# A change to a kernel

A Trainium2 kernel in Tile for eight cores. Each change is traced through the code before it is run; then its result is given, and at the end why.

## The inputs

From the reference program:

~~~python
D_MODEL = 1024
BATCH = 1
SEQ = 512
DEPTH = 2
GRID_W = 64
CTX_LEN = 256
EPS = 1e-6
CONV_DIM = 512
CONV_K = 31
MLSTM_HEADS = 4
MLSTM_DIM = 1024
MLSTM_HEAD_DIM = MLSTM_DIM // MLSTM_HEADS
MLSTM_CHUNK = 64
M_INIT = -1e30
ATTN_HEADS = 8
ATTN_KV_HEADS = 2
ATTN_GROUP = ATTN_HEADS // ATTN_KV_HEADS
ATTN_HEAD_DIM = 64
ATTN_DIM = ATTN_HEADS * ATTN_HEAD_DIM
KV_DIM = ATTN_KV_HEADS * ATTN_HEAD_DIM
Q_BLOCK = 128
ROPE_THETA = 10000.0
D_FF = 2816
FFN_CONV_K = 3
N_BRANCH = 3
IN_SIZES = (2 * CONV_DIM, 3 * MLSTM_DIM, MLSTM_DIM, 4 * MLSTM_HEADS, ATTN_DIM, KV_DIM, KV_DIM, N_BRANCH * D_MODEL)
N_IN = sum(IN_SIZES)
kernel_name = "hybrid_conv_mlstm_gqa_prefix_dit_block"
_drawn_inputs = setup_float32
def setup_float32(seed: int = 0) -> dict:
    key = jax.random.key(0)
    ks = jax.random.split(key, 32)
    f32 = jnp.float32
    D = D_MODEL
    L = DEPTH
    def nrm(i, shape, scale):
        return jax.random.normal(ks[i], shape, f32) * scale
    fb = jnp.linspace(3.0, 6.0, MLSTM_HEADS, dtype=f32)
    zh = jnp.zeros((MLSTM_HEADS,), f32)
    gate_base = jnp.concatenate([zh, fb, zh, fb])
    return {
        "x": nrm(0, (BATCH, SEQ, D), 1.0),
        "c": nrm(1, (BATCH, D), 1.0),
        "ctx": nrm(2, (BATCH, CTX_LEN, D), 1.0),
        "c_ctx": nrm(3, (D,), 1.0),
        "ada_w": nrm(4, (L, D, 6 * D), 0.5 * D ** -0.5),
        "ada_b": nrm(5, (L, 6 * D), 0.02),
        "norm1_w": 1.0 + nrm(6, (L, D), 0.02),
        "norm2_w": 1.0 + nrm(7, (L, D), 0.02),
        "w_in": nrm(8, (L, D, N_IN), D ** -0.5),
        "branch_gate_b": nrm(9, (L, N_BRANCH * D), 0.02),
        "conv_dw_w": nrm(10, (L, CONV_K, CONV_DIM), CONV_K ** -0.5),
        "conv_dw_b": nrm(11, (L, CONV_DIM), 0.02),
        "conv_ln_w": 1.0 + nrm(12, (L, CONV_DIM), 0.02),
        "conv_ln_b": nrm(13, (L, CONV_DIM), 0.02),
        "w_conv_out": nrm(14, (L, CONV_DIM, D), CONV_DIM ** -0.5),
        "mlstm_gate_b": gate_base + nrm(15, (L, 4 * MLSTM_HEADS), 0.1),
        "mlstm_norm_w": 1.0 + nrm(16, (L, MLSTM_DIM), 0.02),
        "w_mlstm_out": nrm(17, (L, MLSTM_DIM, D), MLSTM_DIM ** -0.5),
        "q_norm_w": 1.0 + nrm(18, (L, ATTN_HEAD_DIM), 0.02),
        "k_norm_w": 1.0 + nrm(19, (L, ATTN_HEAD_DIM), 0.02),
        "w_attn_out": nrm(20, (L, ATTN_DIM, D), ATTN_DIM ** -0.5),
        "w_out": nrm(21, (L, D, D), D ** -0.5),
        "ffn_w_up": nrm(22, (L, D, 2 * D_FF), D ** -0.5),
        "ffn_conv_w": nrm(23, (L, FFN_CONV_K, 2 * D_FF), FFN_CONV_K ** -0.5),
        "ffn_conv_b": nrm(24, (L, 2 * D_FF), 0.02),
        "ffn_w_down": nrm(25, (L, D_FF, D), D_FF ** -0.5),
    }
def setup_float32(seed=0):
    import zlib
    import numpy as np
    out = dict(_drawn_inputs(seed))
    spreads = {}
    factors = {'norm1_w': 7.08,
     'norm2_w': 6.32,
     'branch_gate_b': 8.0,
     'conv_dw_b': 8.0,
     'conv_ln_w': 8.0,
     'conv_ln_b': 8.0,
     'mlstm_norm_w': 8.0,
     'q_norm_w': 8.0,
     'k_norm_w': 8.0,
     'ffn_conv_b': 6.809}
    for name, (base, spread) in spreads.items():
        noise = np.random.default_rng([zlib.crc32(name.encode()), seed]).standard_normal(out[name].shape)
        drawn = base * np.exp(spread * noise) if base else spread * noise
        out[name] = jnp.asarray(drawn.astype(out[name].dtype))
    for name, factor in factors.items():
        out[name] = (out[name] * factor).astype(out[name].dtype)
    return out
def setup_inputs():
    return {k: jnp.asarray(v).astype(jnp.bfloat16) for k, v in setup_float32(0).items()}
~~~

## The kernel

This version passes the check below. Parts that the changes do not touch are left out, as marked.

~~~python
import numpy as np
import ml_dtypes
import concourse.bass as bass
from concourse import mybir
BF = mybir.dt.bfloat16
H = mybir.dt.float16
F32 = mybir.dt.float32
ACTF = mybir.ActivationFunctionType
ALU = mybir.AluOpType
AXX = mybir.AxisListType.X
RG = [list(range(8))]
ALL8 = ("core_a", "core_b", "hbm")
EPS = 1e-6
P = 128
BIG = 1e30
A_N1, A_N2, A_ADAB, A_C, A_CC, A_QK = 0, 8, 16, 22, 30, 38
NA = 39
R_BGB, R_LNW, R_LNB, R_CDB, R_QK, R_FW, R_FB, R_DW, R_MN = 0, 3, 7, 11, 12, 13, 31, 37, 68
NB = 69
C_Q, C_K, C_V, C_AV, C_G, C_AQ, C_AK, C_CA, C_CG, C_MO, C_BG = (
    0, 256, 512, 640, 704, 720, 784, 848, 912, 976, 1104)
NWI = 1488
def input_shard_spec():
    return {
        "x": (None, ALL8, None),
        "ctx": (None, ALL8, None),
        "ada_w": (None, None, ALL8),
        "ada_b": (None, ALL8),
        "conv_dw_w": (None, None, ALL8),
        "conv_dw_b": (None, ALL8),
    }
def _constants():
# ... lines 33 to 38 left out
    row = np.repeat(np.arange(8, dtype=np.float32), 64)
    col = np.tile(np.arange(64, dtype=np.float32), 8)
    inv = (10000.0 ** (-np.arange(16, dtype=np.float32) / 16)).astype(np.float32)
    ang = np.concatenate([row[:, None] * inv, col[:, None] * inv], axis=-1)
    cos = np.tile(np.cos(ang).T, (4, 1)).astype(np.float32)
    sin = np.tile(np.sin(ang).T, (4, 1)).astype(np.float32)
# ... lines 45 to 62 left out
def kernel(tc, ins, outs):
    nc = tc.nc
    V, G, T = nc.vector, nc.gpsimd, nc.tensor
# ... lines 66 to 73 left out
    with es:
        es.enter_context(nc.allow_low_precision(reason="16-bit stages feeding 16-bit matmuls"))
        cp = es.enter_context(tc.sbuf_pool(name="const", bufs=1))
        wp = es.enter_context(tc.sbuf_pool(name="weights", bufs=1))
        ap_ = es.enter_context(tc.sbuf_pool(name="acts", bufs=1))
# ... lines 79 to 82 left out
        def pa(name="pa"):
            return psA.tile([P, 512], F32, name=name, tag="A")
        def pb(name="pb"):
            return psB.tile([P, 512], F32, name=name, tag="B")
        def pm(name="pm"):
            return psM.tile([P, 512], F32, name=name, tag="M")
        def bcast(ap, axis, n):
            a = ap.unsqueeze(axis)
            shp = list(a.shape)
            shp[axis] = n
            return a.broadcast_to(shp)
        def v8(ap, n):
            return ap.rearrange("p (r t) -> p r t", t=n)
        nosync = mybir.DependencyInfo(mybir.DependencyClass.NoSync, mybir.DependencyReason.DATA)
        class Act:
            load, phase = None, []
            def _do(self, i):
                if self.load is not None:
                    tc.add_manual_dep(i.ins, self.load.ins.name, nosync, reason="table order")
                self.phase.append(i)
                return i
            def table(self, name):
                i = nc.scalar.preload_act_table_set(name)
                for j in self.phase:
                    tc.add_manual_dep(i.ins, j.ins.name, nosync, reason="table order")
                self.load, self.phase = i, []
            def activation(self, out, in_, func, **k):
                i = nc.scalar.activation(out, in_, func, **k)
                return self._do(i) if func in (ACTF.Exp, ACTF.Ln, ACTF.Tanh, ACTF.Silu) else i
            def copy(self, *a, **k):
                return nc.scalar.copy(*a, **k)
        S = Act()
        def set_log():
            S.table("natural_log_exp_and_others")
        def set_exp():
            S.table("exp_and_others")
        def set_silu():
            S.table("silu_and_others")
        def after(first, then):
            tc.add_manual_dep(then.ins, first.ins.name,
                              mybir.DependencyInfo(mybir.DependencyClass.Sync, mybir.DependencyReason.DATA),
                              reason="keep weight loads out of the exchange")
        class Queue:
            last = None
            def dma_start(self, **k):
                i = nc.sync.dma_start(**k)
                if self.last is not None:
                    tc.add_manual_dep(i.ins, self.last.ins.name, nosync, reason="load order")
                self.last = i
                return i
        SP = Queue()
        wib = {}
        wa, va, vb, wi, wg16, wca, wml, wo, wu, wd = {}, {}, {}, {}, {}, {}, {}, {}, {}, {}
        def load_ada(l):
            wa[l] = wp.tile([P, 8, 768], BF, name=f"wa{l}", tag=("X0", "wu")[l])
            SP.dma_start(out=wa[l][:], in_=ins["ada_w"][l].rearrange("(k p) n -> p k n", p=P))
        def load_va(l, part):
            if part == 0:
                va[l] = cp.tile([NA, P], BF, name=f"va{l}")
                V.memset(va[l][:], 0.0)
                rows = [(A_C, 8, ins["c"][0]), (A_CC, 8, ins["c_ctx"])] if l == 0 else []
            else:
                rows = [(A_ADAB, 6, ins["ada_b"][l]), (A_N1, 8, ins["norm1_w"][l]), (A_N2, 8, ins["norm2_w"][l])]
                for j, nm_ in ((0, "q_norm_w"), (64, "k_norm_w")):
                    SP.dma_start(out=va[l][A_QK:A_QK + 1, j:j + 64], in_=ins[nm_][l:l + 1, :])
            for r, n, src in rows:
                SP.dma_start(out=va[l][r:r + n, :], in_=src.rearrange("(r n) -> r n", n=P))
        def load_vb(l, part):
            t = vb[l]
            def ld(r, n, src, w=P):
                SP.dma_start(out=t[r:r + n, 0:w], in_=src)
# ... lines 154 to 162 left out
        def load_vb2(l, ld):
            for h in range(2):
                for b in range(3):
                    w = P if b < 2 else 96
                    o = h * 2816 + b * P
                    ld(R_FW + (h * 3 + b) * 3, 3, ins["ffn_conv_w"][l][:, bass.ds(pid * 352 + o, w)], w)
                o = h * 2816
                ld(R_FB + h * 3, 2, ins["ffn_conv_b"][l][bass.ds(pid * 352 + o, 256)].rearrange("(r n) -> r n", n=P))
                ld(R_FB + h * 3 + 2, 1, ins["ffn_conv_b"][l:l + 1, bass.ds(pid * 352 + o + 256, 96)], 96)
        def win_piece(l, t, c0, n, off):
            return SP.dma_start(out=t[:, :, c0:c0 + n],
                                in_=ins["w_in"][l][:, bass.ds(off, n)].rearrange("(k p) n -> p k n", p=P))
        def load_win(l):
            t = wp.tile([P, 8, C_MO], BF, name=f"wi{l}", tag="wi")
            wi[l] = t
            def ld(c0, n, off):
                return win_piece(l, t, c0, n, off)
# ... lines 180 to 183 left out
            g = wp.tile([P, 8, 16], BF, name=f"wg{l}", tag="wg")
# ... lines 185 to 193 left out
        def load_wib(l):
            t = wp.tile([P, 8, 512], BF, name=f"wib{l}", tag="wib")
            wib[l] = t
            first = win_piece(l, t, 0, 128, pid * 128 + 4096)
            for i in range(3):
                win_piece(l, t, 128 * (i + 1), 128, pid * 128 + (5904 + 1024 * i))
            return first
        def load_wca(l):
            wca[l] = wp.tile([P, 8, 1024], BF, name=f"wca{l}", tag="X0")
            d = SP.dma_start(out=wca[l][:, 0:4], in_=ins["w_attn_out"][l].rearrange("(k p) n -> p k n", p=P))
            SP.dma_start(out=wca[l][:, 4:8], in_=ins["w_conv_out"][l].rearrange("(k p) n -> p k n", p=P))
            return d
        def load_wml(l):
            wml[l] = wp.tile([P, 8, 1024], BF, name=f"wml{l}", tag="X1")
            return SP.dma_start(out=wml[l][:], in_=ins["w_mlstm_out"][l].rearrange("(k p) n -> p k n", p=P))
        def load_wo(l):
            wo[l] = wp.tile([P, 8, 1024], BF, name=f"wo{l}", tag="X2")
            return SP.dma_start(out=wo[l][:], in_=ins["w_out"][l].rearrange("(k p) n -> p k n", p=P))
        def load_ffn(l):
            wu[l] = wp.tile([P, 8, 704], BF, name=f"wu{l}", tag="wu")
            for h in range(2):
                d = SP.dma_start(out=wu[l][:, :, 352 * h:352 * h + 352],
                                 in_=ins["ffn_w_up"][l][:, bass.ds(pid * 352 + 2816 * h, 352)].rearrange("(k p) n -> p k n", p=P))
            wd[l] = wp.tile([P, 3, 1024], BF, name=f"wd{l}", tag="wd")
            SP.dma_start(out=wd[l][:, 0:2, :],
                         in_=ins["ffn_w_down"][l][bass.ds(pid * 352, 256), :].rearrange("(k p) n -> p k n", p=P))
            SP.dma_start(out=wd[l][0:96, 2, :], in_=ins["ffn_w_down"][l][bass.ds(pid * 352 + 256, 96), :])
            return d
        cb = cp.tile([P, 576], BF, name="cb")
        cf = cp.tile([P, 640], F32, name="cf")
        cs16 = cp.tile([P, 1024], H, name="cs16")
        xn = ap_.tile([96, 1024], BF, name="xn", tag="rs")
        sel = cp.tile([P, 4], F32, name="sel")
        gb16 = cp.tile([P, 2, 16], BF, name="gb16")
        for l in range(2):
            vb[l] = cp.tile([P, P], BF, name=f"vb{l}")
# ... lines 230 to 238 left out
        SP.dma_start(out=sel[:], in_=d_sel[bass.ds(pid * P, P), :])
        gbf = ins["mlstm_gate_b"].rearrange("l n -> (l n)").unsqueeze(0).broadcast_to([P, 32])
        SP.dma_start(out=gb16[:].rearrange("p l n -> p (l n)"), in_=gbf)
        win0 = load_win(0)
# ... lines 243 to 245 left out
        ident, eye2, rot, bones, ones = (cb[:, 0:128], cb[:, 128:192], cb[:, 192:320], cb[:, 320:448], cb[:, 448:576])
        identf, tri, msk = cf[:, 0:128], (cf[:, 128:256], cf[:, 256:384]), (cf[:, 384:512], cf[:, 512:640])
        cosT, sinT = cs16[:, 0:512], cs16[:, 512:1024]
        eps = cp.tile([P, 1], F32, name="eps")
        V.memset(eps[:], EPS)
        onesf = cp.tile([P, P], F32, name="onesf")
        V.memset(onesf[:], 1.0)
        zero6 = cp.tile([P, 6], F32, name="zero6")
        V.memset(zero6[:], 0.0)
        st = cp.tile([P, 6, 64], F32, name="st")
        G.memset(st[:], 0.0)
        mr = cp.tile([64, 768], F32, name="mr")
        G.memset(mr[:], 0.0)
        NU = 416
        ub = cp.tile([P, NU], H, name="ub")
        G.memset(ub[:], 0.0)
        avt = cp.tile([P, 6, 66], H, name="avt")
        G.memset(avt[:], 1.0)
        vv = cp.tile([P, 6, 130], H, name="vv")
        G.memset(vv[:], 1.0)
        identh = cp.tile([P, P], H, name="identh")
        V.tensor_copy(identh[:], ident)
        kta = cp.tile([P, 768], H, name="kta")
        G.memset(kta[:], 1.0)
        qta = cp.tile([P, 768], H, name="qta")
        warm = cp.tile([P, 6], F32, name="warm")
        G.partition_broadcast(warm[:], zero6[0:1, :])
        xt = cp.tile([P, 8, 96], F32, name="xt")
        pst = psA.tile([P, 8, 96], BF, name="pst", tag="A")
        for k in range(8):
            T.transpose(pst[:, k, :], xn[0:96, k * P:(k + 1) * P], ident[0:96, 0:96])
        V.tensor_copy(xt[:], pst[:])
        vta, vt, wdg, mods, A1, A2, gbs = {}, {}, {}, {}, {}, {}, {}
        def rsqrt_act(out, in_, scale):
            S.activation(out, in_, ACTF.Ln, bias=eps[0:in_.shape[0], :], scale=scale)
            S.activation(out, out, ACTF.Exp, scale=-0.5)
        def prep_va(l, anchor=None):
            n = NA
            ps = psA.tile([P, P], BF, name="psva", tag="A")
            i = T.transpose(ps[:, 0:n], va[l][0:n, :], ident[0:n, 0:n])
            if anchor is not None:
                tc.add_manual_dep(i.ins, anchor.ins.name, nosync, reason="not before")
            vta[l] = cp.tile([P, NA], F32, name=f"vta{l}")
            V.tensor_copy(vta[l][:, 0:n], ps[:, 0:n])
            V.tensor_scalar(vta[l][0:64, A_QK:A_QK + 1], vta[l][0:64, A_QK:A_QK + 1], 0.125, None, ALU.mult)
        def prep_vb(l, anchor):
            ps = psA.tile([P, P], BF, name="psvb", tag="A")
            i = T.transpose(ps[:], vb[l][:], ident)
            tc.add_manual_dep(i.ins, anchor.ins.name, nosync, reason="not before")
            t = cp.tile([P, P], F32, name=f"vt{l}")
            vt[l] = t
            V.tensor_copy(t[:], ps[:])
            V.tensor_scalar(t[:, R_BGB:R_BGB + 3], t[:, R_BGB:R_BGB + 3], 0.5, None, ALU.mult)
            V.tensor_scalar(t[:, R_MN:R_MN + 1], t[:, R_MN:R_MN + 1], 0.5, None, ALU.mult)
            w2 = cp.tile([P, 17, 2], BF, name=f"w2{l}")
            V.memset(w2[:], 0.0)
            for p, q, a, n, tap in ((0, 0, 1, 15, 1), (0, 1, 1, 16, 0), (1, 0, 0, 16, 0), (1, 1, 1, 15, 1)):
                V.tensor_scalar(w2[64 * p:64 * p + 64, a:a + n, q], t[0:64, R_DW + tap:R_DW + tap + 2 * n - 1:2], 0.5, None,
                                ALU.mult)
            wdg[l] = cp.tile([P, 34, 64], BF, name=f"wdg{l}", tag="wdg")
            V.tensor_tensor(wdg[l][:], bcast(eye2, 1, 34), bcast(w2[:].rearrange("p s q -> p (s q)"), 2, 64), ALU.mult)
        def prep_gates(l):
            tmp = rp.tile([P, 8, 4, 4], F32, name="gtmp", tag="w512", bufs=2)
            V.tensor_tensor(tmp[:].rearrange("p k a h -> p (k a) h"),
                            wg16[l][:].rearrange("p k (a h) -> p (k a) h", h=4),
                            bcast(sel[:], 1, 32), ALU.mult)
            V.tensor_reduce(wi[l][:, :, C_G:C_G + 4], tmp[:], AXX, ALU.add)
            tmp2 = rp.tile([P, 4, 4], F32, name="gtmp2")
            V.tensor_tensor(tmp2[:], gb16[:, l].rearrange("p (a h) -> p a h", h=4), bcast(sel[:], 1, 4), ALU.mult)
            gbs[l] = cp.tile([P, 4], F32, name=f"gbs{l}")
            V.tensor_reduce(gbs[l][:], tmp2[:], AXX, ALU.add)
        def exchange(out, in_, stream=None, **kw):
            with tc.collective(replica_groups=RG, shared_outs=[out], sems=1, stream=stream) as cc:
                (recv,) = cc.sems
                inc = cc.remote_dma_broadcast_einops(out, in_, remote_sem=recv, **kw)
                cc.wait_inc(recv, inc, acquire=[out])
        silu = cp.tile([P, 8, 4], H, name="silu")
        def prep_silu():
            cT = vta[0][:, A_C:A_C + 16].rearrange("p (v k) -> p k v", v=2)
            ce = cp.tile([P, 8, 2], F32, name="ce")
            V.tensor_scalar(ce[:], cT, -80.0, None, ALU.max)
            S.activation(ce[:], ce[:], ACTF.Exp, scale=-1.0)
            V.tensor_scalar(ce[:], ce[:], 1.0, None, ALU.add)
            V.reciprocal(ce[:], ce[:])
            V.tensor_tensor(ce[:], cT, ce[:], ALU.mult)
            V.tensor_copy(silu[:, :, 0:2], ce[:])
            V.tensor_tensor(silu[:, :, 2:4], ce[:], silu[:, :, 0:2], ALU.subtract)
        def ada(l):
            ps = pa("psada")
            for i in range(6):
                for k in range(8):
                    T.matmul(ps[:, 4 * i:4 * i + 4], wa[l][:, k, i * P:(i + 1) * P], silu[:, k, :],
                             start=(k == 0), stop=(k == 7))
            ms = cp.tile([P, 6, 2], F32, name=f"ms{l}")
            p3 = ps[:, 0:24].rearrange("p (i v) -> p i v", v=4)
            V.tensor_tensor(ms[:], p3[:, :, 2:4], bcast(vta[l][:, A_ADAB:A_ADAB + 6], 2, 2), ALU.add)
            done = V.tensor_tensor(ms[:], ms[:], p3[:, :, 0:2], ALU.add)
            gm = cp.tile([P, 8, 12], F32, name=f"gm{l}")
            exchange(gm[:], ms[:].rearrange("p i v -> p (i v)"), stream="m", repeat="R p f -> S p R f")
            return gm, done
        def prep_mods(l, gm):
            m = gm[:].rearrange("p r w -> p (r w)").rearrange("p (c k v) -> p c k v", c=6, k=8)
            mods[l] = m
            for D, c, r in ((A1, 1, A_N1), (A2, 4, A_N2)):
                D[l] = cp.tile([P, 8, 2], F32, name=f"A{c}{l}")
                V.scalar_tensor_tensor(D[l][:], m[:, c], 1.0, bcast(vta[l][:, r:r + 8], 2, 2), ALU.add, ALU.mult)
        def norm_gather(l, which, t0, late_mod=False):
# ... lines 353 to 355 left out
            g = ap_.tile([P, 8, 8, Tn], H, name=f"G{which}{l}", tag="g")
            sq = rp.tile([P, 8, 96], BF, name="sq", tag="b96", bufs=3)
# ... lines 358 to 363 left out
            r = rp.tile([P, 96], F32, name="rn")
            rsqrt_act(r[:, 0:Tn], ps[:, 0:Tn], 1.0 / 1024)
            xa = ap_.tile([P, 8, 96], F32, name=f"xa{which}{l}", tag="rs")
# ... lines 367 to 373 left out
            hs_ = rp.tile([P, 8, Tn], H, name=f"hs{Tn}", tag="b96", bufs=3)
# ... lines 375 to 384 left out
        g_first, done = norm_gather(0, 1, 0, True)
# ... lines 386 to 394 left out
        def layer(l, g):
# ... lines 396 to 399 left out
            W = wi[l]
            glt = ap_.tile([P, 8, 768], H, name=f"gl{l}", tag="gl")
# ... lines 402 to 409 left out
            pmm = [None]
            def proj(c0, n, do_c=True, px_=pa, pc_=pa):
                Wt = W
                if c0 >= C_MO:
# ... lines 414 to 423 left out
            rx = ap_.tile([P, 8, 6, Tn], H, name=f"rx{l}", tag="q23")
# ... lines 425 to 429 left out
            for ps, o, n, *_ in segs:
                e = rp.tile([P, 512], H, name="ce_", tag="b512", bufs=6)
                S.activation(e[0:64, 0:n], ps[64:128, 0:n], ACTF.Tanh, scale=0.5)
                for p in range(2):
                    V.scalar_tensor_tensor(ub[64 * p:64 * p + 64, o:o + n // 2], e[0:64, p:n:2], 1.0, ps[0:64, p:n:2],
                                           ALU.add, ALU.mult)
            prep_gates(l)
            gt = ap_.tile([P, 6, 4], F32, name=f"gt{l}", tag="gt")
            for pr in range(3):
                ps = pa("psvg")
                for j in range(2):
                    b = pr * 2 + j
                    for k in range(8):
                        T.matmul(ps[:, 196 * j:196 * j + 196], gl[k][:, b * P:(b + 1) * P], W[:, k, C_V:C_V + 196], start=(k == 0), stop=(k == 7))
                p3 = ps[:, 0:392].rearrange("p (j c) -> p j c", j=2)
                V.tensor_tensor(gt[:, 2 * pr:2 * pr + 2, :], p3[:, :, 192:196], bcast(gbs[l][:], 1, 2), ALU.add)
                S.copy(vv[:, 2 * pr:2 * pr + 2, 0:128], p3[:, :, 0:128])
                S.copy(avt[:, 2 * pr:2 * pr + 2, 0:64], p3[:, :, 128:192])
            set_log()
            fpre = gt[:, :, 1:4:2]
            lf = ap_.tile([P, 2, 6], F32, name=f"lf{l}", tag="lf")
            lfv = lf[:].rearrange("p d b -> p b d")
            t1 = ap_.tile([P, 6, 2], F32, name=f"t1{l}", tag="t1")
            S.activation(t1[:], fpre, ACTF.Abs)
            S.activation(t1[:], t1[:], ACTF.Exp, scale=-1.0)
            S.activation(t1[:], t1[:], ACTF.Ln, bias=1.0)
            V.scalar_tensor_tensor(lfv, fpre, 0.0, t1[:], ALU.min, ALU.subtract)
            aqk = proj(C_AQ, 128, True, pb, pb)
            asq = []
            for ps, n in zip(aqk, (512, 256)):
                sq = rp.tile([P, 512], BF, name="asq", tag="b512", bufs=6)
                S.activation(sq[:, 0:n], ps[:, 0:n], ACTF.Square)
                asq.append(sq)
            psc = pa("psc")
            for d in range(2):
                T.matmul(psc[:, 6 * d:6 * d + 6], tri[d], lf[:, d, :], start=True, stop=True)
            T.matmul(psc[:, 12:24], onesf[:], lf[:].rearrange("p d b -> p (d b)"), start=True, stop=True)
            tot = ap_.tile([P, 2, 6], F32, name=f"tot{l}", tag="tot")
            V.tensor_copy(tot[:].rearrange("p d b -> p (d b)"), psc[:, 12:24])
            ex = ap_.tile([P, 2, 6], F32, name=f"ex{l}", tag="ex")
            V.tensor_tensor_scan(ex[:, 0, :], tot[:, 0, :], zero6[:], 0.0, ALU.add, ALU.add)
            V.tensor_tensor_scan(ex[:, 1, 1::-1], tot[:, 1, 1::-1], zero6[:, 0:2], 0.0, ALU.add, ALU.add)
            V.tensor_tensor_scan(ex[:, 1, 5:1:-1], tot[:, 1, 5:1:-1], zero6[:, 0:4], ex[:, 1, 0:1], ALU.add, ALU.add)
            V.tensor_tensor(ex[:], ex[:], tot[:], ALU.subtract)
            fc = ap_.tile([P, 2, 6], F32, name=f"fc{l}", tag="fc")
            V.tensor_tensor(fc[:], psc[:, 0:12].rearrange("p (d b) -> p d b", d=2), ex[:], ALU.add)
            aa = ap_.tile([P, 2, 6], F32, name=f"aa{l}", tag="aa")
            V.tensor_tensor(aa[:], gt[:, :, 0:4:2].rearrange("p b d -> p d b"), fc[:], ALU.subtract)
            V.tensor_copy(st[:, :, 0:64:32], aa[:].rearrange("p d b -> p b d"))
            V.tensor_scalar(aa[:], aa[:], -float(np.log(16.0)), None, ALU.add)
            rs = ap_.tile([64, 768], F32, name=f"rs{l}", tag="rs")
            for b0, nb in ((0, 2), (2, 4)):
                ps = pb("psr")
                for j in range(nb):
                    T.transpose(ps[0:64, j * P:(j + 1) * P], st[:, b0 + j, :], identf)
                V.tensor_copy(rs[0:33, b0 * P:(b0 + nb) * P], ps[0:33, 0:nb * P])
            V.tensor_tensor_scan(mr[0:1, :], rs[0:1, :], rs[0:1, :], -1e30, ALU.max, ALU.max)
            V.tensor_tensor_scan(mr[32:33, 255::-1], rs[32:33, 255::-1], rs[32:33, 255::-1], -1e30, ALU.max, ALU.max)
            V.tensor_tensor_scan(mr[32:33, 767:255:-1], rs[32:33, 767:255:-1], rs[32:33, 767:255:-1], mr[32:33, 0:1],
                                 ALU.max, ALU.max)
            mbt = ap_.tile([P, 2, 768], F32, name=f"mb{l}", tag="mb")
            mb = [mbt[:, d, :] for d in range(2)]
            for d in range(2):
                G.partition_broadcast(mb[d], mr[32 * d:32 * d + 1, :])
            ar = []
            for sq, n in zip(asq, (512, 256)):
                p2 = pa("p2")
                T.matmul(p2[:, 0:n], bones, sq[:, 0:n], start=True, stop=True)
                r = rp.tile([P, 512], F32, name="ar", tag="w512", bufs=2)
                rsqrt_act(r[:, 0:n], p2[:, 0:n], 1.0 / 64)
                ar.append(r)
            ay = []
            for ps, r, n in zip(aqk, ar, (512, 256)):
                y = rp.tile([P, 512], H, name="ay", tag="b512", bufs=6)
                V.scalar_tensor_tensor(y[:, 0:n], ps[:, 0:n], vta[l][:, A_QK:A_QK + 1], r[:, 0:n], ALU.mult, ALU.mult)
                ay.append(y)
            qt = ap_.tile([P, 2, 768], H, name=f"qt{l}", tag="qt")
            kt = ap_.tile([P, 2, 768], H, name=f"kt{l}", tag="kt")
            anchors = []
            def project_q(j):
                px, pc = proj(C_Q + 128 * j, 128, want)
                S.copy(qt[:, j, 256:768], px[:])
                if want:
                    S.copy(qt[:, j, 0:256], pc[:, 0:256])
            def project_k(j):
                px, pc = proj(C_K + 128 * j, 128)
                anchors.append(pmm[0])
                (S.copy if j == 0 else V.tensor_copy)(kt[:, j, 256:768], px[:])
                S.copy(kt[:, j, 0:256], pc[:, 0:256])
            project_q(0)
            y = ay[0]
            p3 = pb("p3")
            T.matmul(p3[:], rot, y[:], start=True, stop=True)
            a = rp.tile([P, 512], H, name="ac", tag="b512", bufs=6)
            V.tensor_tensor(a[:], y[:], cosT, ALU.mult)
            b = rp.tile([P, 512], H, name="as", tag="b512", bufs=6)
            V.tensor_tensor(b[:], p3[:], sinT, ALU.mult)
            V.tensor_tensor(qta[0:64, 256:768], a[0:64], b[0:64], ALU.add)
            V.tensor_tensor(kta[0:64, 256:768], a[64:128], b[64:128], ALU.add)
            V.tensor_copy(qta[0:64, 0:256], ay[1][0:64, 0:256])
            V.tensor_copy(kta[0:64, 0:256], ay[1][64:128, 0:256])
            project_q(1)
            project_k(0)
            psm = pa("psmt")
            for b in range(6):
                T.transpose(psm[:, 64 * b:64 * b + 64], mr[:, b * P:(b + 1) * P], identf[0:64, 0:64])
            emc = ap_.tile([P, 2, 6], F32, name=f"emc{l}", tag="emc")
            V.tensor_tensor(emc[:], psm[:, 0:384].rearrange("p (b w) -> p w b", w=64)[:, 0:64:32, :], fc[:], ALU.add)
            V.tensor_scalar(emc[:], emc[:], -80.0, None, ALU.max)
            S.activation(emc[:], emc[:], ACTF.Exp, scale=-1.0)
            project_k(1)
            prep_vb(l, anchors[-1])
            if want:
                prep_va(1, anchors[-1])
                gm1 = ada(1)[0]
                load_ffn(0)
                load_win(1)
            PT = {}
            def weights(lo, nq, tile_):
                PT[lo] = lambda d, sb: tile_[:, d, sb]
                n = nq * P
                q0 = lo // P
                for sb in range(q0 + nq):
                    i = sb - q0
                    for d in range(2):
                        bias = aa[:, d, sb:sb + 1]
                        o = PT[lo](d, sb)
                        if i < 0:
                            S.activation(o[:, 0:n], mb[d][:, lo:lo + n], ACTF.Exp, scale=-1.0, bias=bias)
                            continue
                        dg = rp.tile([P, P], F32, name="dg", tag="dg", bufs=4)
                        V.scalar_tensor_tensor(dg[:], mb[d][:, lo + i * P:lo + (i + 1) * P], bias, msk[d], ALU.subtract, ALU.max)
                        S.activation(o[:, i * P:(i + 1) * P], dg[:], ACTF.Exp, scale=-1.0)
                        oa, ob = ((i + 1) * P, n) if d == 0 else (0, i * P)
                        if ob > oa:
                            S.activation(o[:, oa:ob], mb[d][:, lo + oa:lo + ob], ACTF.Exp, scale=-1.0, bias=bias)
            def scores(lo, nq):
                n = nq * P
                q0 = lo // P
                for sb in range(q0 + nq):
                    p1 = pa("ms")
                    for j in range(2):
                        T.matmul(p1[:, 0:n], kt[:, j, sb * P:(sb + 1) * P], qt[:, j, lo:lo + n], start=(j == 0), stop=(j == 1))
                    i = sb - q0
                    for d in range(2):
                        a, b = (0, n) if i < 0 else ((i * P, n) if d == 0 else (0, (i + 1) * P))
                        o = PT[lo](d, sb)[:, a:b]
                        V.tensor_tensor(o, p1[:, a:b], o, ALU.mult)
            reads = []
            def readout(lo, nq):
                q0 = lo // P
                pt_ = psB.tile([P, 512], BF, name="pht", tag="B")
                for i in range(nq):
                    tb = q0 + i
                    ps = pb("num")
                    for d in range(2):
                        if d == 0:
                            sbs = list(range(tb + 1))
                        elif lo:
                            sbs = [0, 1] + list(range(tb, 6))
                        else:
                            sbs = list(range(tb, 2))
                        for sb in sbs:
                            mm = T.matmul(ps[:, 129 * d:129 * d + 129], PT[lo](d, sb)[:, i * P:(i + 1) * P], vv[:, sb, 0:129],
                                     start=(sb == sbs[0]), stop=(sb == sbs[-1]))
                    dn = rp.tile([P, 2], F32, name="dnm", bufs=4)
                    S.activation(dn[:], ps[:, 128:258:129], ACTF.Abs)
                    V.tensor_tensor(dn[:], dn[:], emc[:, :, tb], ALU.max)
                    V.reciprocal(dn[:], dn[:])
                    h0 = rp.tile([P, P], F32, name="h0", tag="dg", bufs=4)
                    S.activation(h0[:], ps[:, 0:128], ACTF.Copy, scale=dn[:, 0:1])
                    h1 = rp.tile([P, P], BF, name="h1", bufs=2)
                    V.scalar_tensor_tensor(h1[:], ps[:, 129:257], dn[:, 1:2], h0[:], ALU.mult, ALU.add)
                    T.transpose(pt_[:, i * P:(i + 1) * P], h1[:], ident)
                reads.append(mm)
                tt, tn = (xs, 64) if lo else (cs_, 32)
                V.tensor_copy(snd[:, :, 1, tt].bitcast(BF), v8(pt_[:, 0:nq * P], tn))
            core = ap_.tile([P, 6144], H, name=f"core{l}", tag="gl")
# ... lines 608 to 611 left out
            ptx = ap_.tile([P, 2, 6, 512], H, name=f"PTx{l}", tag="q01")
# ... lines 613 to 615 left out
            sndg = ap_.tile([P, 8, 4, Tn], H, name=f"sndg{l}", tag="mb")
            for _, o, n, tt, tn in segs:
                ps = pb("pcv")
                m = n // 2
                for j in range(17):
                    T.matmul(ps[:, 0:m], wdg[l][:, 2 * j:2 * j + 2, :].rearrange("p q c -> p (q c)"),
                             ub[:, o + j - 8:o + j - 8 + m], start=(j == 0), stop=(j == 16))
                for q in range(2):
                    S.activation(snd[0:64, :, 0, tt][:, :, q:tn:2], v8(ps[64 * q:64 * q + 64, 0:m], tn // 2), ACTF.Identity,
                                 bias=vt[l][64 * q:64 * q + 64, R_CDB:R_CDB + 1])
            exchange(rx[0:64, :, 0, :], snd[0:64, :, 0, :], stream="c", rearrange="R p S t -> S p R t")
            nm = ap_.tile([P, 6], F32, name=f"nm{l}", tag="nm")
            for qb in range(0 if want else 2, 6):
                p1 = pa("s1")
                T.matmul(p1[:, 0:256], qta[0:64, qb * P:(qb + 1) * P], kta[0:64, 0:256], start=True, stop=True)
                V.reduce_max(nm[:, qb:qb + 1], p1[:, 0:256], AXX)
                if qb >= 2:
                    p2 = pb("s2")
                    T.matmul(p2[:], qta[0:64, qb * P:(qb + 1) * P], kta[0:64, 256:768], start=True, stop=True)
                    t = rp.tile([P, 1], F32, name="nm2")
                    V.reduce_max(t[:], p2[:], AXX)
                    V.tensor_tensor(nm[:, qb:qb + 1], nm[:, qb:qb + 1], t[:], ALU.max)
            for lo, nb in ((256, 4), (0, 2)) if want else ((256, 4),):
                pr_ = pb("pnm")
                for j in range(nb):
                    T.transpose(pr_[0:1, j * P:(j + 1) * P], nm[:, lo // P + j:lo // P + j + 1], identf)
                V.tensor_scalar(qta[64:65, lo:lo + nb * P], pr_[0:1, 0:nb * P], -1.0, None, ALU.mult)
            def attention(lo, nb):
                n = nb * P
                kbs = 6 if lo else 2
                pe = []
                for kb in range(kbs):
                    p1 = pa("sT")
                    T.matmul(p1[:, 0:n], kta[0:65, kb * P:(kb + 1) * P], qta[0:65, lo:lo + n], start=True, stop=True)
                    e = (pe_x if lo else pe_c)[:, kb, :]
                    S.activation(e[:, 0:n], p1[:, 0:n], ACTF.Exp)
                    pe.append(e)
                po = pb("po")
                for i in range(nb):
                    for kb in range(kbs):
                        T.matmul(po[:, 65 * i:65 * i + 65], pe[kb][:, i * P:(i + 1) * P], avt[:, kb, 0:65],
                                 start=(kb == 0), stop=(kb == kbs - 1))
                p3 = po[:, 0:65 * nb].rearrange("p (i c) -> p i c", c=65)
                rd = rp.tile([P, 4], F32, name="rd")
                V.reciprocal(rd[:, 0:nb], p3[:, :, 64])
                ao = rp.tile([P, 4, 64], H, name="ao", tag="b512", bufs=6)
                V.tensor_tensor(ao[:, 0:nb, :], p3[:, :, 0:64], bcast(rd[:, 0:nb], 2, 64), ALU.mult)
                pt_ = psB.tile([P, 512], H, name="pat", tag="B")
                for i in range(nb):
                    T.transpose(pt_[0:64, i * P:(i + 1) * P], ao[:, i, :], identh[:])
                tt, tn = (xs, 64) if lo else (cs_, 32)
                S.copy(snd[64:128, :, 0, tt], v8(pt_[0:64, 0:n], tn))
            attention(256, 4)
            scores(256, 4)
            if want:
                attention(0, 2)
            exchange(rx[64:128, :, 0, :], snd[64:128, :, 0, :], stream="a", rearrange="R p S t -> S p R t")
            ps = pa("psl")
            for r in range(8):
                T.matmul(ps[:, 0:Tn], ones[0:64, :], rx[0:64, r, 0, :], start=(r == 0), stop=(r == 7))
            mu = rp.tile([P, 96], F32, name="mu")
            V.tensor_scalar(mu[:, 0:Tn], ps[:, 0:Tn], 1.0 / 512, None, ALU.mult)
            xc = rp.tile([P, 4, 96], F32, name="xc", tag="t96", bufs=4)
            for j in range(2):
                V.tensor_tensor(xc[64 * j:64 * j + 64, :, 0:Tn], rx[0:64, j:8:2, 0, :], bcast(mu[0:64, 0:Tn], 1, 4), ALU.subtract)
            sq = rp.tile([P, 4, 96], BF, name="sqc", tag="b96", bufs=3)
            S.activation(sq[:, :, 0:Tn], xc[:, :, 0:Tn], ACTF.Square)
            ps = pa("psl2")
            for r in range(4):
                T.matmul(ps[:, 0:Tn], ones, sq[:, r, 0:Tn], start=(r == 0), stop=(r == 3))
            rl = rp.tile([P, 96], F32, name="rl")
            rsqrt_act(rl[:, 0:Tn], ps[:, 0:Tn], 1.0 / 512)
            V.tensor_tensor(xc[:, :, 0:Tn], xc[:, :, 0:Tn], bcast(rl[:, 0:Tn], 1, 4), ALU.mult)
            V.tensor_tensor(xc[:, :, 0:Tn], xc[:, :, 0:Tn], bcast(vt[l][:, R_LNW:R_LNW + 4], 2, Tn), ALU.mult)
            V.tensor_tensor(xc[:, :, 0:Tn], xc[:, :, 0:Tn], bcast(vt[l][:, R_LNB:R_LNB + 4], 2, Tn), ALU.add)
            zc = rp.tile([P, 4, 96], F32, name="zc", tag="t96", bufs=4)
            V.tensor_scalar(zc[:, :, 0:Tn], xc[:, :, 0:Tn], -40.0, None, ALU.max)
            S.activation(zc[:, :, 0:Tn], zc[:, :, 0:Tn], ACTF.Exp, scale=-1.0)
            S.activation(zc[:, :, 0:Tn], zc[:, :, 0:Tn], ACTF.Ln, bias=1.0)
            S.activation(zc[:, :, 0:Tn], zc[:, :, 0:Tn], ACTF.Exp, scale=-1.0)
            yc = rp.tile([P, 4, 96], H, name="yc", tag="yc", bufs=1)
            V.tensor_tensor(yc[:, :, 0:Tn], xc[:, :, 0:Tn], zc[:, :, 0:Tn], ALU.mult)
            if want:
                scores(0, 2)
                readout(0, 2)
            readout(256, 4)
            exchange(rx[:, :, 1, :], snd[:, :, 1, :], stream="h", rearrange="R p S t -> S p R t")
            set_exp()
            at = rp.tile([P, 4, 96], H, name="at", tag="b96", bufs=3)
            for j in range(2):
                V.tensor_copy(at[64 * j:64 * j + 64, :, 0:Tn], rx[64:128, j:8:2, 0, :])
            for i in range(4):
                px, pc = proj(C_MO + 128 * i, 128, want, pm, pm)
                bias = 0.0 if i == 0 else vt[l][:, R_BGB + i - 1:R_BGB + i]
                S.activation(sndg[:, :, i, xs], v8(px[:], 64), ACTF.Tanh, scale=0.5, bias=bias)
                if want:
                    S.activation(sndg[:, :, i, cs_], v8(pc[:, 0:256], 32), ACTF.Tanh, scale=0.5, bias=bias)
                w = vt[l][:, R_MN:R_MN + 1] if i == 0 else 0.5
                V.tensor_scalar(sndg[:, :, i, :], sndg[:, :, i, :], w, w, ALU.mult, ALU.add)
                if i == 0:
                    exchange(rx[:, :, 2, :], sndg[:, :, 0, :], stream="c", rearrange="R p S t -> S p R t")
            exchange(rx[:, :, 3:6, :], sndg[:, :, 1:4, :], stream="g", rearrange="R p S b t -> S p R b t")
            set_log()
            if want:
                prep_mods(1, gm1)
            def branch(pool, w, k0, nk, src, half):
                ps = pool("br")
                for j in range(4):
                    c0 = (half * 4 + j) * P
                    for r in range(nk):
                        T.matmul(ps[:, j * Tn:(j + 1) * Tn], w[:, k0 + r, c0:c0 + P], src[:, r, 0:Tn],
                                 start=(r == 0), stop=(r == nk - 1))
                return ps
            def gated(ps, half, i):
                t = rp.tile([P, 4, 96], F32, name=f"mt{i}", tag="t96", bufs=4)
                V.tensor_tensor(t[:, :, 0:Tn], ps[:, 0:4 * Tn].rearrange("p (j t) -> p j t", j=4),
                                rx[:, half * 4:half * 4 + 4, 3 + i, :], ALU.mult)
                return t
            bra = [branch(pb, wca[l], 0, 4, at, half) for half in range(2)]
            brc = [branch(pm, wca[l], 4, 4, yc, half) for half in range(2)]
            hm = rx[:, :, 1, :].bitcast(BF)
            sq = rp.tile([P, 8, 96], BF, name="sqm", tag="b96", bufs=3)
            S.activation(sq[:, 0:4, 0:Tn], hm[:, 0:4], ACTF.Square)
            V.tensor_tensor(sq[:, 4:8, 0:Tn], hm[:, 4:8], hm[:, 4:8], ALU.mult)
            y = ap_.tile([P, 8, 96], F32, name=f"ym{l}", tag="rs")
            V.tensor_tensor(y[:, :, 0:Tn], hm, rx[:, :, 2, :], ALU.mult)
            ps = pa("psm")
            for r in range(8):
                T.matmul(ps[:, (r // 2) * Tn:(r // 2 + 1) * Tn], ones, sq[:, r, 0:Tn], start=(r % 2 == 0), stop=(r % 2 == 1))
            rm = rp.tile([P, 4, 96], F32, name="rm", tag="t96", bufs=4)
            rsqrt_act(rm[:, :, 0:Tn], ps[:, 0:4 * Tn].rearrange("p (h t) -> p h t", h=4), 1.0 / 256)
            ymb = rp.tile([P, 8, 96], H, name="ymb", tag="b96", bufs=3)
# ... lines 748 to 751 left out
            mg = rp.tile([P, 8, 96], H, name="mg", tag="b96", bufs=3)
            brm = [branch(pa, wml[l], 0, 8, ymb, half) for half in range(2)]
            part = []
            for half in range(2):
                ta, tb_ = gated(bra[half], half, 2), gated(brc[half], half, 0)
                V.tensor_tensor(ta[:, :, 0:Tn], ta[:, :, 0:Tn], tb_[:, :, 0:Tn], ALU.add)
                part.append(ta)
            for half in range(2):
                tm = gated(brm[half], half, 1)
                V.tensor_tensor(mg[:, half * 4:half * 4 + 4, 0:Tn], tm[:, :, 0:Tn], part[half][:, :, 0:Tn], ALU.add)
            def residual(ps, half, c):
                p4 = ps[:, 0:4 * Tn].rearrange("p (j t) -> p j t", j=4)
                hs = slice(half * 4, half * 4 + 4)
                t = rp.tile([P, 4, 96], F32, name="rst", tag="t96", bufs=4)
                for v, s in ((0, xs), (1, cs_)):
                    if s.stop > s.start:
                        V.tensor_tensor(t[:, :, s], p4[:, :, s], bcast(mods[l][:, c, hs, v], 2, s.stop - s.start), ALU.mult)
                V.tensor_tensor(xt[:, hs, t0:96], xt[:, hs, t0:96], t[:, :, 0:Tn], ALU.add)
            for half in range(2):
                residual(branch(pa, wo[l], 0, 8, mg, half), half, 2)
            g2, _ = norm_gather(l, 2, t0)
            set_silu()
            act01 = ap_.tile([P, 2, 768], BF, name=f"act01{l}", tag="qt")
            act2 = ap_.tile([P, 1, 768], BF, name=f"act2{l}", tag="kt")
            act = [act01[:, 0, :], act01[:, 1, :], act2[:, 0, :]]
            fsegs = [(256, 512, xs, 64)] + ([(0, 256, cs_, 32)] if want else [])
            gated_load = want
            for i in range(3):
                n = P if i < 2 else 96
                if i != 1:
                    full = ap_.tile([P, 2, 768], F32, name=f"fy{i}{l}", tag="mb")
                    bufs = {256: [full[:, h_, 256:768] for h_ in range(2)], 0: [full[:, h_, 0:256] for h_ in range(2)]}
                else:
                    half_ = ap_.tile([P, 768], F32, name=f"fyc{l}", tag="rs")
                    bufs = {256: [rp.tile([P, 512], F32, name=f"fyx{hh}", tag="w512", bufs=2) for hh in range(2)],
                            0: [half_[:, 0:256], half_[:, 256:512]]}
                for lo, w, tt, tn in fsegs:
                    ys = []
                    for hh in range(2):
                        ps = pa("psu")
                        for k in range(8):
                            c0 = hh * 352 + i * P
# ... lines 794 to 800 left out
                        cw = R_FW + (hh * 3 + i) * 3
                        S.activation(y[0:n, 0:w], ps[0:n, 0:w], ACTF.Identity, scale=vt[l][0:n, cw + 1:cw + 2],
                                     bias=vt[l][0:n, R_FB + hh * 3 + i:R_FB + hh * 3 + i + 1])
                        V.scalar_tensor_tensor(y[0:n, 1:w], ps[0:n, 0:w - 1], vt[l][0:n, cw:cw + 1], y[0:n, 1:w],
# ... lines 805 to 810 left out
            snd2 = ap_.tile([P, 2, 8, 4, Tn], BF, name=f"snd2{l}", tag="q01")
            rx2 = ap_.tile([P, 2, 8, 4, Tn], BF, name=f"rx2{l}", tag="q23")
# ... lines 813 to 826 left out
            if not want:
                os_ = ap_.tile([64, 2, 512], BF, name="os", tag="rs")
                og = wp.tile([64, 2, 8, 512], BF, name="og", tag="X0")
# ... lines 830 to 844 left out
~~~

## The check

Each version is built for the chip and then run in the instruction-level simulator with its race detector on. The run must end, and the outputs must be finite and agree with the reference within bounds. A version can fail by a data race, a semaphore race, a deadlock, NaN or inf, wrong values, a read of memory that it has not written, or a refusal by the build. The simulator fills memory that was never written with NaN and refuses most reads of bytes that still belong to an earlier tile. Tile gives a tile its slot at its first write; tiles of one tag take their slots in the order in which the code first writes them, while other ready work may be reordered; a deadlock over slots is found when the kernel is built.

## Change 1, to the kernel above

~~~diff
--- before.py
+++ after.py
@@ -252,10 +252,14 @@
         V.memset(onesf[:], 1.0)
         zero6 = cp.tile([P, 6], F32, name="zero6")
         V.memset(zero6[:], 0.0)
-        st = cp.tile([P, 6, 64], F32, name="st")
+        st = cp.tile([P, 64], F32, name="st")
         G.memset(st[:], 0.0)
-        mr = cp.tile([64, 768], F32, name="mr")
-        G.memset(mr[:], 0.0)
+        loc = cp.tile([64, P], F32, name="loc")
+        G.memset(loc[:], 0.0)
+        neg = cp.tile([64, P], F32, name="neg")
+        G.memset(neg[:], -1e30)
+        car = cp.tile([1, 64], F32, name="car")
+        G.memset(car[:], -1e30)
         NU = 416
         ub = cp.tile([P, NU], H, name="ub")
         G.memset(ub[:], 0.0)
@@ -268,8 +272,6 @@
         kta = cp.tile([P, 768], H, name="kta")
         G.memset(kta[:], 1.0)
         qta = cp.tile([P, 768], H, name="qta")
-        warm = cp.tile([P, 6], F32, name="warm")
-        G.partition_broadcast(warm[:], zero6[0:1, :])
         xt = cp.tile([P, 8, 96], F32, name="xt")
         pst = psA.tile([P, 8, 96], BF, name="pst", tag="A")
         for k in range(8):
@@ -475,22 +477,31 @@
             V.tensor_tensor(fc[:], psc[:, 0:12].rearrange("p (d b) -> p d b", d=2), ex[:], ALU.add)
             aa = ap_.tile([P, 2, 6], F32, name=f"aa{l}", tag="aa")
             V.tensor_tensor(aa[:], gt[:, :, 0:4:2].rearrange("p b d -> p d b"), fc[:], ALU.subtract)
-            V.tensor_copy(st[:, :, 0:64:32], aa[:].rearrange("p d b -> p b d"))
+            V.tensor_copy(st[:].rearrange("p (d w) -> p d w", d=2)[:, :, 0:6], aa[:])
             V.tensor_scalar(aa[:], aa[:], -float(np.log(16.0)), None, ALU.add)
-            rs = ap_.tile([64, 768], F32, name=f"rs{l}", tag="rs")
-            for b0, nb in ((0, 2), (2, 4)):
-                ps = pb("psr")
-                for j in range(nb):
-                    T.transpose(ps[0:64, j * P:(j + 1) * P], st[:, b0 + j, :], identf)
-                V.tensor_copy(rs[0:33, b0 * P:(b0 + nb) * P], ps[0:33, 0:nb * P])
-            V.tensor_tensor_scan(mr[0:1, :], rs[0:1, :], rs[0:1, :], -1e30, ALU.max, ALU.max)
-            V.tensor_tensor_scan(mr[32:33, 255::-1], rs[32:33, 255::-1], rs[32:33, 255::-1], -1e30, ALU.max, ALU.max)
-            V.tensor_tensor_scan(mr[32:33, 767:255:-1], rs[32:33, 767:255:-1], rs[32:33, 767:255:-1], mr[32:33, 0:1],
-                                 ALU.max, ALU.max)
+            psr = pa("psr")
+            T.transpose(psr[0:64, 0:128], st[:], identf)
+            V.tensor_tensor_scan(loc[0:6, :], psr[0:6, 0:128], neg[0:6, :], -1e30, ALU.max, ALU.max)
+            V.tensor_tensor_scan(loc[32:38, ::-1], psr[32:38, 127::-1], neg[32:38, :], -1e30, ALU.max, ALU.max)
+            T.matmul(psr[0:1, 128:134], loc[0:6, 127:128], identf[0:6, 0:6], start=True, stop=True)
+            T.matmul(psr[0:1, 136:142], loc[32:38, 0:1], identf[32:38, 32:38], start=True, stop=True)
+            V.tensor_tensor_scan(car[0:1, 1:6], psr[0:1, 128:133], neg[0:1, 0:5], -1e30, ALU.max, ALU.max)
+            V.tensor_tensor_scan(car[0:1, 32:38:5], psr[0:1, 137:135:-1], neg[0:1, 0:2], -1e30, ALU.max, ALU.max)
+            V.tensor_tensor_scan(car[0:1, 36:33:-1], psr[0:1, 141:138:-1], neg[0:1, 0:3], car[0:1, 37:38], ALU.max, ALU.max)
+            T.matmul(psr[0:64, 144:145], car[0:1, 0:64], onesf[0:1, 0:1], start=True, stop=True)
+            cc_ = ap_.tile([64, 1], F32, name=f"cc{l}", tag="cc")
+            V.tensor_copy(cc_[:], psr[0:64, 144:145])
+            mr = ap_.tile([64, P], F32, name=f"mr{l}", tag="mr")
+            V.tensor_scalar(mr[:], loc[:], cc_[:, 0:1], None, ALU.max)
             mbt = ap_.tile([P, 2, 768], F32, name=f"mb{l}", tag="mb")
             mb = [mbt[:, d, :] for d in range(2)]
-            for d in range(2):
-                G.partition_broadcast(mb[d], mr[32 * d:32 * d + 1, :])
+            for b0, nb in ((2, 4), (0, 2)):
+                for d in range(2):
+                    ps = pa("psb")
+                    for j in range(nb):
+                        r = 32 * d + b0 + j
+                        T.matmul(ps[:, j * P:(j + 1) * P], identf[0:64, r:r + 1].broadcast_to([64, P]), mr[:], start=True, stop=True)
+                    (V.tensor_copy if d else S.copy)(mb[d][:, b0 * P:(b0 + nb) * P], ps[:, 0:nb * P])
             ar = []
             for sq, n in zip(asq, (512, 256)):
                 p2 = pa("p2")
@@ -531,15 +542,14 @@
             project_q(1)
             project_k(0)
             psm = pa("psmt")
-            for b in range(6):
-                T.transpose(psm[:, 64 * b:64 * b + 64], mr[:, b * P:(b + 1) * P], identf[0:64, 0:64])
+            T.transpose(psm[:, 0:64], mr[:], identf[0:64, 0:64])
             emc = ap_.tile([P, 2, 6], F32, name=f"emc{l}", tag="emc")
-            V.tensor_tensor(emc[:], psm[:, 0:384].rearrange("p (b w) -> p w b", w=64)[:, 0:64:32, :], fc[:], ALU.add)
+            V.tensor_tensor(emc[:], psm[:, 0:64].rearrange("p (d w) -> p d w", d=2)[:, :, 0:6], fc[:], ALU.add)
             V.tensor_scalar(emc[:], emc[:], -80.0, None, ALU.max)
             S.activation(emc[:], emc[:], ACTF.Exp, scale=-1.0)
             project_k(1)
-            prep_vb(l, anchors[-1])
             if want:
+                prep_vb(0, anchors[-1])
                 prep_va(1, anchors[-1])
                 gm1 = ada(1)[0]
                 load_ffn(0)
@@ -581,7 +591,7 @@
                 pt_ = psB.tile([P, 512], BF, name="pht", tag="B")
                 for i in range(nq):
                     tb = q0 + i
-                    ps = pb("num")
+                    ps = pa("num")
                     for d in range(2):
                         if d == 0:
                             sbs = list(range(tb + 1))
@@ -593,8 +603,8 @@
                             mm = T.matmul(ps[:, 129 * d:129 * d + 129], PT[lo](d, sb)[:, i * P:(i + 1) * P], vv[:, sb, 0:129],
                                      start=(sb == sbs[0]), stop=(sb == sbs[-1]))
                     dn = rp.tile([P, 2], F32, name="dnm", bufs=4)
-                    S.activation(dn[:], ps[:, 128:258:129], ACTF.Abs)
-                    V.tensor_tensor(dn[:], dn[:], emc[:, :, tb], ALU.max)
+                    V.scalar_tensor_tensor(dn[:], ps[:, 128:258:129], -1.0, emc[:, :, tb], ALU.mult, ALU.max)
+                    V.tensor_tensor(dn[:], dn[:], ps[:, 128:258:129], ALU.max)
                     V.reciprocal(dn[:], dn[:])
                     h0 = rp.tile([P, P], F32, name="h0", tag="dg", bufs=4)
                     S.activation(h0[:], ps[:, 0:128], ACTF.Copy, scale=dn[:, 0:1])
@@ -624,6 +634,7 @@
                     S.activation(snd[0:64, :, 0, tt][:, :, q:tn:2], v8(ps[64 * q:64 * q + 64, 0:m], tn // 2), ACTF.Identity,
                                  bias=vt[l][64 * q:64 * q + 64, R_CDB:R_CDB + 1])
             exchange(rx[0:64, :, 0, :], snd[0:64, :, 0, :], stream="c", rearrange="R p S t -> S p R t")
+            scores(256, 4)
             nm = ap_.tile([P, 6], F32, name=f"nm{l}", tag="nm")
             for qb in range(0 if want else 2, 6):
                 p1 = pa("s1")
@@ -666,7 +677,6 @@
                 tt, tn = (xs, 64) if lo else (cs_, 32)
                 S.copy(snd[64:128, :, 0, tt], v8(pt_[0:64, 0:n], tn))
             attention(256, 4)
-            scores(256, 4)
             if want:
                 attention(0, 2)
             exchange(rx[64:128, :, 0, :], snd[64:128, :, 0, :], stream="a", rearrange="R p S t -> S p R t")
@@ -718,6 +728,7 @@
             set_log()
             if want:
                 prep_mods(1, gm1)
+                prep_vb(1, anchors[-1])
             def branch(pool, w, k0, nk, src, half):
                 ps = pool("br")
                 for j in range(4):
@@ -735,8 +746,7 @@
             brc = [branch(pm, wca[l], 4, 4, yc, half) for half in range(2)]
             hm = rx[:, :, 1, :].bitcast(BF)
             sq = rp.tile([P, 8, 96], BF, name="sqm", tag="b96", bufs=3)
-            S.activation(sq[:, 0:4, 0:Tn], hm[:, 0:4], ACTF.Square)
-            V.tensor_tensor(sq[:, 4:8, 0:Tn], hm[:, 4:8], hm[:, 4:8], ALU.mult)
+            V.tensor_tensor(sq[:, :, 0:Tn], hm, hm, ALU.mult)
             y = ap_.tile([P, 8, 96], F32, name=f"ym{l}", tag="rs")
             V.tensor_tensor(y[:, :, 0:Tn], hm, rx[:, :, 2, :], ALU.mult)
             ps = pa("psm")
~~~

### Trace

1. The diff, hunk by hunk.
 - Setup: `st` becomes [P,64]. `loc` [64,P] (0), `neg` [64,P] (-1e30) and `car` [1,64] (-1e30) are new. The old `mr` and `warm` go.
 - Stabiliser: one transpose into a tag-A bank `psr`, scans on 6 rows per direction, three small matmuls into the same bank, `cc_` (tag "cc"), `mr` (tag "mr"), then eight-plus-four broadcast matmuls into `mb`.
 - `psm` becomes one transpose; `emc` reads columns 0:6 and 32:38.
 - `prep_vb(0)` goes under `want`; `prep_vb(1)` moves to late layer 0.
 - `readout`: `num` moves from tag B to tag A; |x| is formed on VectorE.
 - `scores(256, 4)` moves before `nm`; `sqm` is squared wholly on VectorE.

2. Layout of `st`. The copy writes `[:, :, 0:6]` of (d w), w=32: columns 0..5 and 32..37. `aa[:]` is [P,2,6], so the shapes match. After the transpose, psr rows 0..5 are the forward blocks and rows 32..37 the backward ones; the other rows are 0 from `G.memset(st[:], 0.0)`. All 64 rows are defined.

3. Local scans. Forward: `loc[0:6, :]` is the running max from psr columns 0..127. Backward: psr 127..0 goes to `loc[32:38, ::-1]`, so column t holds the max over s ≥ t. `neg[32:38, :]` starts in quadrant 1, as does the output. Each scan has one PSUM tensor input, which the PSUM page of the Trainium skill permits. The -1e30 operand leaves max unchanged.

4. Is the carry right? Forward block maxima land in psr 128..133 and backward in 136..141. `car[0:1, 1:6]` scans 128..132: car[1]=b0, car[3]=max(b0..b2), car[5]=max(b0..b4); car[0] stays -1e30.
 - Backward order in the old code: blocks 1,0, then 5,4,3,2. `car[0:1, 32:38:5]` is cells 32 and 37, from 137 (block 1) and 136 (block 0): car[32]=b1, car[37]=max(b1,b0).
 - Cells 36,35,34 then take 141,140,139 with initial car[37]: blocks 4,3,2 get b5; b5,b4; b5,b4,b3. car[33] stays -1e30 for block 1. This equals the old scan.

5. Are unused rows finite? Cells 6..31 and 38..63 of `car` are -1e30, so cc_ is -1e30 there and `mr` = max(0, -1e30) = 0. In the broadcast, `identf[0:64, r:r+1]` multiplies the 64 rows of `mr` by one 1 and zeros; every term is finite, so column n gets mr[r,n].
 - For b0=2, nb=4, r runs 2..5 and 34..37; for b0=0, r runs 0,1,32,33. All 768 columns of both `mb[d]` are written before `weights` reads them. Width is at most 512 fp32, one bank.

6. PE placement of the three small matmuls. First: `T.matmul(psr[0:1, 128:134], loc[0:6, 127:128], identf[0:6, 0:6]`, operands from partition 0, K=6: row group 0. Second: `T.matmul(psr[0:1, 136:142], loc[32:38, 0:1], identf[32:38, 32:38]`, operands from partition 32: row group 32. Both outputs start at partition 0 of one tile `psr`, so same bank, same quadrant, disjoint columns. Question: does anything hold the second until the first has finished writing?

7. Waits in front of them. Matmul one reads loc written by scan one, and writes the bank that scan two also reads, so the serialising of same-bank pairs of two engines makes it wait for scan two as well. Matmul two needs scan two, already waited for. No VectorE instruction lies between them, so no other data dependency separates the pair. Two TensorE instructions get queue order only.

8. Is queue order enough? Matmuls in different row groups run concurrently, about 4 ns apart in the TensorE page of the Trainium skill; finishing in program order does not stop their writes overlapping. The PSUM page says that different row tiles may not access one bank at once, that software must order them, and that such a pair on one bank × quadrant raises a collision at four or more fp32 columns. Here each writes six. Tile's bank protection excepts exactly this pair. The suspicion stands: an unordered PSUM bank conflict in both layers.

9. The third matmul, `psr[0:64, 144:145]` from `car[0:1, 0:64]`, is back in row group 0, but it needs the `car` scans, which read both results on VectorE. It is ordered. Its start flag clears bits, not data, and nothing accumulates in `psr`.

10. `emc`: the transpose of `mr` gives [P,64], and `(d w)` with w=32 sliced 0:6 gives [P,2,6] in d,b order, as `fc` has. Correct.

11. `readout`: dn = max(-x, emc), then max(dn, x), which is max(|x|, emc). Each instruction has one PSUM input. `num` on tag A holds a bank until `h1`; `pht` on B lives through the loop as before. The number of A slots is set in left-out lines, but each `num` releases after its own reads, so no cycle shows.

12. `scores(256, 4)` earlier: `PT[256]` is filled in left-out lines 613–615, placed before the conv loop; `qt` and `kt` are written by the project calls. In-place products on `ptx` finish before `readout`. Attention uses other tiles. No reader of the old place is lost.

13. `prep_vb(1, anchors[-1])` in layer 0: `wdg` tag reuse needs the layer-0 conv matmuls done, and they are earlier in program order. `vt1` and `w21` have own names, and layer 0 keeps `vt[0]`. Who loads `vb[1]` lies in left-out lines, so that point stays open without a finding.

14. `sqm`: both inputs are the same `hm`, [P,8,Tn], one quadrant; all eight rows are written before the `ones` matmuls. `rs` and `warm` removal frees slots without leaving a reader.

15. Weighing: the arithmetic, shapes and initial contents all close. What does not close is step 8: two adjacent matmuls, row groups 0 and 32, writing one bank × quadrant with only queue order between them. It occurs early in layer 0, ahead of anything else in doubt. The forecast is a PSUM bank conflict reported as a data race; doubt remains over whether other PE work separates the pair or the check treats queue order as sufficient.

Verdict before the run: it fails with a data race (chance of passing: 36 in 100).

### Result

The version failed with a data race.

~~~text
concourse.bass_interp.WorkerRaceCondition: Worker process crashed during simulation: 1 (exit code 1), 2 (exit code 1), 3 (exit code 1), 4 (exit code 1), 5 (exit code 1), 6 (exit code 1), 7 (exit code 1), 8 (exit code 1)
Worker 1 raised bass_rust.PsumBankConflict: PSUM bank conflict (core 0): PE WRITE(psr_511) and the earlier PE WRITE(psr_511) both use PSUM bank 2, partitions 0-31, and nothing orders them: the earlier instruction is PE instruction #321 and engine PE is only synchronized with PE instructions through #308. PSUM collision: two Tensor Engine matmuls from different row tiles (stationary operands at SBUF partitions 0 and 32, tiling mode 32x32) write the same PSUM bank quadrant (partitions 0-0 and 0-0) without ordering. The PE array runs different row tiles of one tiling mode concurrently; on trn2 th [cut]
Prior Instruction I-515 :  PE Matmult wait:S[DVE_88]>=61 out=[dt.float32@psr_511_set+128:[[512, 1], [1, 6]]] in=[dt.float32@cf_118_set:[[640, 6], [1, 6]], dt.float32@loc_186_set+127:[[128, 6], [1, 1]]] start_tensor_calc=True stop_tensor_calc=True tile_size=(32, 32) tile_position=(0, 0)  layer=timed_kernel
Current Instruction I-516 :  PE Matmult out=[dt.float32@psr_511_set+136:[[512, 1], [1, 6]]] in=[dt.float32@cf_118_set+20512:[[640, 6], [1, 6]], dt.float32@loc_186_set+4096:[[128, 6], [1, 1]]] start_tensor_calc=True stop_tensor_calc=True tile_size=(32, 32) tile_position=(32, 0)  update:S[PE_88]+=8 layer=timed_kernel
Prior Instruction Traceback:
File "kernel.py", line 852, in kernel
layer(0, g_first)
File "kernel.py", line 486, in layer
T.matmul(psr[0:1, 128:134], loc[0:6, 127:128], identf[0:6, 0:6], start=True, stop=True)
~~~

## Trying a fix

Step 8 found this fault: I-515 writes columns 128..133 from row tile 0 and I-516 writes 136..141 from row tile 32, both in bank 2 of psr_511, partitions 0-31. The second needs its own PSUM tile, as live tiles never share a bank.

~~~diff
--- before.py
+++ after.py
@@ -485,8 +485,9 @@
             V.tensor_tensor_scan(loc[32:38, ::-1], psr[32:38, 127::-1], neg[32:38, :], -1e30, ALU.max, ALU.max)
             T.matmul(psr[0:1, 128:134], loc[0:6, 127:128], identf[0:6, 0:6], start=True, stop=True)
-            T.matmul(psr[0:1, 136:142], loc[32:38, 0:1], identf[32:38, 32:38], start=True, stop=True)
+            psk = pa("psk")
+            T.matmul(psk[0:1, 136:142], loc[32:38, 0:1], identf[32:38, 32:38], start=True, stop=True)
             V.tensor_tensor_scan(car[0:1, 1:6], psr[0:1, 128:133], neg[0:1, 0:5], -1e30, ALU.max, ALU.max)
-            V.tensor_tensor_scan(car[0:1, 32:38:5], psr[0:1, 137:135:-1], neg[0:1, 0:2], -1e30, ALU.max, ALU.max)
-            V.tensor_tensor_scan(car[0:1, 36:33:-1], psr[0:1, 141:138:-1], neg[0:1, 0:3], car[0:1, 37:38], ALU.max, ALU.max)
+            V.tensor_tensor_scan(car[0:1, 32:38:5], psk[0:1, 137:135:-1], neg[0:1, 0:2], -1e30, ALU.max, ALU.max)
+            V.tensor_tensor_scan(car[0:1, 36:33:-1], psk[0:1, 141:138:-1], neg[0:1, 0:3], car[0:1, 37:38], ALU.max, ALU.max)
             T.matmul(psr[0:64, 144:145], car[0:1, 0:64], onesf[0:1, 0:1], start=True, stop=True)
             cc_ = ap_.tile([64, 1], F32, name=f"cc{l}", tag="cc")
~~~

psk and psr are live together, so the two row tiles write different banks in both layers, and the third matmul into psr waits for the scans. Tag A must hold two tiles at once; brm already holds two. Both scans read only columns that the second matmul wrote. The remaining risk is a later fault that the early stop hid, likely around the moved scores, prep_vb(1) or the left-out loads. Chance of passing: 77 in 100.

The patched version passed the check.

The run confirms that giving the row-32 matmul its own tile `psk` cures the fault: both carry matmuls remain, with no order added between them. It gives up one more tag-A slot while `psr` is live, and the pass shows that the pool has room for it. The forecast's fear of a fault that the early stop hid did not come true in the check. The patched version was not run on a chip.

## Why change 1 failed

The rule is on the PSUM page of the Trainium skill: two TensorE writes from different row tiles of one tiling mode may not go to one PSUM bank × quadrant without ordering. Tile leaves such a pair to queue order.

Before the change nothing here needed that order. The scans ran over all the blocks of a row in SBUF, the last of them with `mr[32:33, 0:1]` as its initial value, and no carry matmul existed.

The chip can go wrong too: the PSUM page measured this pair raising error 1004 at four or more fp32 columns, and each matmul here writes six.

The trace in hindsight. The forecast was right. Steps 6 to 8 decided it, and they hold. Step 7's claim that matmul one's wait also covers scan two fits the message, in which the first matmul waits on VectorE and the second carries no wait. Step 15 left two doubts: whether other PE work separates the pair, and whether the check takes queue order as sufficient. The message settles both: nothing orders the pair, and queue order does not suffice.

Step 11 (slots of tag A), step 12 (`PT[256]` filling) and step 13 (`vb[1]` loads) rested partly on left-out lines. The patched version keeps the code of these three steps and passed, even with one more tile on tag A. Step 14 is inexact on a point that decided nothing: removing the tile `rs` frees no slot, because tag "rs" still serves `xa`, `ym` and others.

To carry over. When a change adds matmuls whose SBUF operands start in different 32-partition groups and nothing but queue order lies between them, check whether their outputs share a PSUM bank and quadrant; queue order on TensorE does not order the writes of different row tiles of one tiling mode. If they do share one, give each row tile its own PSUM tile or order the two writes.
